# A change to a kernel

A Trainium2 kernel in raw Bass. Each change is traced through the code before it is run; then its result is given, and at the end why.

## The inputs

From the reference program:

~~~python
D_MODEL = 1024
BATCH = 1
SEQ = 1024
DEPTH = 2
SSM_HEADS = 16
SSM_HEAD_DIM = 64
SSM_INNER = SSM_HEADS * SSM_HEAD_DIM
SSM_GROUPS = 2
SSM_STATE = 128
SSM_CONV = 5
SSM_CHUNK = 128
SSM_XBC = SSM_INNER + 2 * SSM_GROUPS * SSM_STATE
POOL_WIDTH = D_MODEL
POOL_WINDOWS = (2, 4, 8, 16)
POOL_GROUP = POOL_WIDTH // len(POOL_WINDOWS)
EVEN_IN = SSM_INNER + SSM_XBC + 2 * SSM_HEADS + POOL_WIDTH
EVEN_MIX = SSM_INNER + POOL_WIDTH
ATT_HEADS = 8
ATT_HEAD_DIM = 64
ATT_BLOCK = 128
REL_BUCKETS = 32
REL_MAX_DIST = 128
FF = 2816
FF_CONV = 3
EPS = 1e-6
N_EVEN = (DEPTH + 1) // 2
N_ODD = DEPTH // 2
kernel_name = 'hybrid_ssd_pool_diffattn_encoder'
~~~

The reference program's inputs, by name, type and shape:

~~~text
x: float32 [1, 1024, 1024]
c: float32 [1, 1024]
norm_g: float32 [2, 4, 1024]
w_ada: float32 [2, 1024, 6144]
b_ada: float32 [2, 6144]
e_w_in: float32 [1, 1024, 3616]
e_conv_w: float32 [1, 5, 1536]
e_conv_b: float32 [1, 1536]
e_dt_bias: float32 [1, 2, 16]
e_a_log: float32 [1, 2, 16]
e_d_skip: float32 [1, 16]
e_ssm_norm: float32 [1, 1024]
e_pool_w: float32 [1, 4, 256, 256]
e_pool_scale: float32 [1, 1024]
e_w_out: float32 [1, 2048, 1024]
o_w_qkv: float32 [1, 1024, 3072]
o_lam_q1: float32 [1, 64]
o_lam_k1: float32 [1, 64]
o_lam_q2: float32 [1, 64]
o_lam_k2: float32 [1, 64]
o_subln: float32 [1, 128]
o_w_o: float32 [1, 1024, 1024]
rel_table: float32 [32, 8]
f_w_up: float32 [2, 1024, 5632]
f_conv_w: float32 [2, 3, 2816]
f_conv_b: float32 [2, 2816]
f_w_down: float32 [2, 2816, 1024]
~~~

## The kernel

This version passes the check below. Parts that the changes do not touch are left out, as marked.

~~~python
from contextlib import ExitStack
import numpy as np
import concourse.bass as bass
from concourse import mybir
P = 128
SEQ = 1024
D = 1024
KT = D // P
CH = SEQ // P
HALF = 512
SSM_HEADS, SSM_HEAD_DIM, SSM_GROUPS, SSM_STATE = 16, 64, 2, 128
HPG = SSM_HEADS // SSM_GROUPS
# ... lines 13 to 35 left out
def build(nc, io, out):
    ctx = ExitStack()
    with ctx:
# ... lines 39 to 42 left out
        def sem(name):
            return ctx.enter_context(nc.semaphore(name))
        X = at("x_res", 0, [P, KT, SEQ])
        Hh = at("h_hi", 32, [P, KT, SEQ], F32R)
# ... lines 47 to 49 left out
        w_hi = at("w_hi", 104, [P, 2, 1024], F32R)
# ... lines 51 to 95 left out
        pG = ctx.enter_context(nc.psum_tensor("psum_gemm", [P, 2, 1024], F32))
        pM = ctx.enter_context(nc.psum_tensor("psum_misc", [P, 2, 1024], F32))
# ... lines 98 to 108 left out
        s_hi, s_lo, s_used = sem("w_hi_done"), sem("w_lo_done"), sem("w_used")
# ... lines 110 to 148 left out
        def split_hi(act, u0, i=0):
# ... lines 150 to 153 left out
            act.activation(w_hi[:, s], w_raw[:, s], ACT.Copy).then_inc(s_hi, 1)
        def split_lo(dve, u0, i=0):
            s = u0 % 2
            dve.wait_ge(s_hi, u0 + 1 + 2 * i)
            dve.tensor_tensor(w_lo[:, s], w_raw[:, s], w_hi[:, s].bitcast(F32), ALU.subtract).then_inc(s_lo, 1)
        def gemm_tile(pe, u0, ps, nk=KT, cw=P, m=0, rh=None, rl=None, k_wait=None, ks=None):
            s = u0 % 2
            for k in ks or range(nk):
                if k_wait:
                    k_wait(k)
                wh = w_hi[:, s, k * cw + m * P:k * cw + m * P + P]
                wl = w_lo[:, s, k * cw + m * P:k * cw + m * P + P]
                for n in range(2):
                    o, c = ps[:, n * HALF:(n + 1) * HALF], slice(n * HALF, (n + 1) * HALF)
                    pe.matmul(o, wh, rh[:, k, c], start=(k == 0), stop=False)
                    pe.matmul(o, wh, rl[:, k, c], start=False, stop=False)
                for n in range(2):
                    o, c = ps[:, n * HALF:(n + 1) * HALF], slice(n * HALF, (n + 1) * HALF)
# ... lines 172 to 184 left out
            for k in range(KT):
                ready(k)
                if k >= 3:
                    act.wait_ge(s_addV, add_v[e] + k - 2)
                act.activation(sq[:, k % 2] if k else sq_sum[:], O[:, k], ACT.Square).then_inc(s_sq, 1)
        def o_square_dve(dve, e, k):
            dve.wait_ge(s_sq, KT * e + k + 1)
            if k >= 2:
                dve.wait_ge(s_addV, add_v[e] + k - 1)
            dve.tensor_tensor(sq_sum[:], sq_sum[:], sq[:, k % 2], ALU.add).then_inc(s_addV, 1)
        def x_squares_act(act, ready):
            for k in range(KT):
                ready(k)
                act.activation(O[:, k], X[:, k], ACT.Square).then_inc(s_sq, 1)
        def add_squares(eng, e, dst, src, added):
            eng.wait_ge(s_sq, KT * e + max(dst, src) + 1)
            eng.tensor_tensor(O[:, dst], O[:, dst], O[:, src], ALU.add).then_inc(added, 1)
        def sums_pe(pe, tile, first=True, last=True):
            for c in range(CH):
                mm = pe.matmul(pM[:, 1, c:c + 1], tile[:, c * P:(c + 1) * P], ones[:, 0:1],
                               start=(first and c == 0), stop=last, skip_group_check=True)
            if last:
                mm.then_inc(s_squ, 1)
        def rows_slot(e):
            return int(e == 5)
        def rows_pe(pe, e):
            pe.wait_ge(s_rs, e + 1)
            for c in range(CH):
                last = pe.matmul(pM[:, rows_slot(e), c * P:(c + 1) * P], rs[:, c:c + 1].to_broadcast([P, P]), ident[:],
                                 start=True, stop=True)
            last.then_inc(s_R, 1)
        def std_act(act, e):
            act.wait_ge(s_squ, e + 1)
            act.activation(std[:, 0:8], pM[:, 1, 0:8], ACT.Sqrt, bias=eps[:, 0:1], scale=1.0 / D).then_inc(s_std, 1)
        def rstd_dve(dve, e):
            dve.wait_ge(s_std, e + 1)
            dve.reciprocal(rs[:, 0:8], std[:, 0:8]).then_inc(s_rs, 1)
        def scale_dve(dve, e, src, a):
            dve.wait_ge(s_R, e + 1)
            for k in range(KT):
                dve.scalar_tensor_tensor(O[:, k], src[:, k], a(k), pM[:, rows_slot(e)], ALU.mult, ALU.mult).then_inc(s_t1, 1)
                yield k
        def res_v(e, k):
            return KT * (e // 2 - 1) + k + 1
        def shift_pe(pe, e, u, x):
            s = (u + x) % 2
            pe.wait_ge(s_lo, u + x + 1)
            for w in (w_hi, w_lo):
                for k in range(KT):
                    mm = pe.matmul(pG[:, 0, 2 * x:2 * x + 2], w[:, s, k * P:(k + 1) * P],
                                   bhl[:, e // 2 - 1, k], start=(w is w_hi and k == 0), stop=(w is w_lo and k == KT - 1),
                                   skip_group_check=True)
            mm.then_inc(s_used, 1)
        def shift_act(act, u):
            act.wait_ge(s_used, u + 2)
            act.activation(cv[:].rearrange("p x b -> p (x b)"), pG[:, 0, 0:4], ACT.Copy)
        def shift_dve(dve, e):
            dve.wait_ge(s_hf, KT * (e // 2 - 1) + 1)
            dve.tensor_tensor(c_in[:], cv[:, :, 0], cv[:, :, 1], ALU.add).then_inc(s_small, 1)
        def unnormed_pe(pe, e, dst):
            n = e // 2 - 1
            pe.wait_ge(s_wf, 32 * (n + 1))
            def unit(k, x):
                for h in range(2):
                    c = slice(h * HALF, (h + 1) * HALF)
                    mm = pe.matmul(dst(x)[:, c], w_f[:, x, k * P:(k + 1) * P], Hf[:, k, c], start=(k == 0), stop=(k == KT - 1))
                if x == 1:
                    mm.then_inc(s_pair, 1)
            for k in range(KT):
                pe.wait_ge(s_hf, KT * n + k + 1)
                unit(k, 0)
                if k == KT - 1:
                    rows_pe(pe, e + 1)
                unit(k, 1)
                if k == KT - 2:
                    pe.wait_ge(s_addV, add_v[e + 2])
                    sums_pe(pe, O[:, 0])
        def load_first(sp, e, u, srcs):
            sp.wait_ge(s_used, u)
            if e == 2:
# ... lines 265 to 270 stand in the diff
            if who == "pe":
                if e == 2:
# ... lines 273 to 283 stand in the diff
                    shift_act(eng, u)
                    for k in range(KT):
                        eng.wait_ge(s_resV, res_v(e, k))
                        eng.activation(Hf[:, k], X[:, k], ACT.Copy, scale=a(k)).then_inc(s_hf, 1)
                        eng.activation(O[:, k], X[:, k], ACT.Square).then_inc(s_sq, 1)
            elif who == "dve":
                rstd_dve(eng, e)
                for k in scale_dve(eng, e, O, g):
                    eng.wait_ge(s_t1, KT * e + k + 1)
                    eng.tensor_tensor(X[:, k], X[:, k], O[:, k], ALU.add).then_inc(s_resV, 1)
                if not last:
                    shift_dve(eng, e)
                    for k in range(1, KT):
                        if k > 1:
                            eng.wait_ge(s_addV, add_v[e + 1] + k - 1)
                        add_squares(eng, e + 1, 0, k, s_addV)
        def lo_pool(n):
            return LO_POOL if n < 2 else 0
        lo_base = [sum(KT - lo_pool(m) for m in range(n)) for n in range(6)]
        def norm(who, eng, e, src, a, b, between=None, after_first=None):
            between = between or (lambda eng: None)
            n = splits[e]
            np = lo_pool(n)
            def lo(k, done):
                eng.wait_ge(s_nh, KT * n + k + 1)
                if b and who == "pool":
                    eng.wait_ge(s_nt, k + 1)
                if b and who == "dve":
                    i = eng.scalar_tensor_tensor(Hl[:, k], O[:, k], b(k), Hh[:, k].bitcast(F32), ALU.add, ALU.subtract)
                else:
                    i = eng.tensor_tensor(Hl[:, k], O[:, k], Hh[:, k].bitcast(F32), ALU.subtract)
                i.then_inc(done, 1)
            if who == "pe":
                if np:
                    rows_pe(eng, e)
                between(eng)
            elif who == "act":
                std_act(eng, e)
                between(eng)
                for k in range(KT):
                    eng.wait_ge(s_t1, KT * e + k + 1)
                    if not np:
                        eng.wait_ge(s_pair, KT * (e // 2 - 1) + k + 1)
                    if b:
                        eng.activation(Hh[:, k], O[:, k], ACT.Identity, bias=b(k)).then_inc(s_nh, 1)
                        if 1 <= k <= np:
                            eng.wait_ge(s_nh, KT * n + k)
                            eng.activation(O[:, k - 1], O[:, k - 1], ACT.Identity, bias=b(k - 1)).then_inc(s_nt, 1)
                    else:
                        eng.activation(Hh[:, k], O[:, k], ACT.Copy).then_inc(s_nh, 1)
                    if k == 0 and after_first:
                        after_first(eng)
            elif who == "dve":
                rstd_dve(eng, e)
                between(eng)
                for k in scale_dve(eng, e, src, a):
                    if not np and k:
                        lo(k - 1, s_nlV)
                    if k == 1 and after_first:
                        after_first(eng)
                for k in range(np or KT - 1, KT):
                    lo(k, s_nlV)
                eng.wait_ge(s_nlV, lo_base[n + 1])
                if np:
                    eng.wait_ge(s_nlP, np * (n + 1))
            else:
                between(eng)
                for k in range(np):
                    lo(k, s_nlP)
        def normed(pe, e, also=None):
            n = splits[e]
            np = lo_pool(n)
            def wait(k):
                if k < np:
                    pe.wait_ge(s_nlP, np * n + k + 1)
                else:
                    pe.wait_ge(s_nlV, lo_base[n] + k - np + 1)
                if also:
                    also(k)
            return wait
# ... lines 364 to 409 left out
        def ada_pe(pe, b):
            pe.wait_ge(*ada_owner(b))
            if b >= ADA_START:
                r = b - ADA_START
                pe.matmul(pM[0:NR, 1, 512:768], pick[:, NR - 1 - r:2 * NR - 1 - r], ada_r[b % 2][:], start=(r == 0),
                          stop=(r == NR - 1), skip_group_check=True).then_inc(s_red, 1)
                return
            for m in range(2):
                last = pe.matmul(pM[:, 1, 512 + 2 * b + m:513 + 2 * b + m], ada_r[b % 2][:, m * P:(m + 1) * P],
# ... lines 419 to 447 left out
        def sp_program(sp):
# ... lines 449 to 469 left out
            for n in range(2):
                sp.dma_start(xin[:, :, n * HALF:(n + 1) * HALF],
                             io["x"][0].rearrange("(c p) d -> p c d", p=P)[:, :, n * HALF:(n + 1) * HALF]
# ... lines 473 to 561 left out
        def setup_pe(pe):
            pe.wait_ge(s_ident, 6)
            pe.wait_ge(s_par, 16 * 11)
            for t in range(4):
                last = pe.transpose(pM[:, 0, t * P:t * P + PR[t]], rows[0:PR[t], t, :], ident[0:PR[t], 0:PR[t]])
# ... lines 567 to 571 left out
            for n in range(4):
                pe.matmul(pG[0:8, n // 2, (n % 2) * HALF:(n % 2) * HALF + HALF], relt[:], onehot[:, n * HALF:(n + 1) * HALF],
# ... lines 574 to 595 left out
        def setup_dve(dve):
            dve.wait_ge(s_parT, 1)
            for t in range(4):
                dve.tensor_copy(par[:, t, 0:PR[t]], pM[:, 0, t * P:t * P + PR[t]]).then_inc(s_parC, 1)
# ... lines 600 to 608 left out
            for n in range(4):
                dve.wait_ge(s_f, n + 2)
                dve.tensor_scalar(frow[:, n * HALF:(n + 1) * HALF], pG[0:8, n // 2, (n % 2) * HALF:(n % 2) * HALF + HALF],
# ... lines 612 to 620 left out
        def ada_direct_pe(pe, b):
            w = ada_src(pe, b)
            for m in range(2):
                for k in range(KT):
                    last = pe.matmul(pM[:, 1, 512 + 2 * b + m:513 + 2 * b + m], w[:, k, m * P:(m + 1) * P], cs_c[:, k:k + 1],
# ... lines 626 to 636 left out
        def first_mods_dve(dve):
# ... lines 638 to 643 left out
            dve.tensor_tensor(mods[:, 0:16], pM[:, 1, 512:528], par[:, 0, 0:16], ALU.add).then_inc(s_mods, 1)
# ... lines 645 to 658 left out
        def inproj_pe(pe):
            def unit(u, hook=None):
                pe.wait_ge(s_lo, u + 1)
                ev_in_wait(pe, u)
                gemm_tile(pe, u, pG[:, u % 2], rh=Hh, rl=Hl, k_wait=hook).then_inc(s_used, 1)
            def pool_product(n):
                pe.wait_ge(s_pg, 2 * (n + 1))
                g = 3 - n
                for m in range(2):
                    for n in range(2):
# ... lines 669 to 671 left out
                        for k in range(2):
                            last = pe.matmul(pM[:, (q % 3) // 2, (q % 3) % 2 * HALF:(q % 3) % 2 * HALF + HALF],
                                             pool_w[:, 2 * g + k, m * P:(m + 1) * P],
                                             pg[:, k, n * HALF:(n + 1) * HALF], start=(k == 0), stop=(k == 1))
# ... lines 676 to 699 left out
        def inproj_act(act):
# ... lines 701 to 703 left out
            def yp_evac(q):
# ... lines 705 to 709 left out
                act.activation(t[:, m, n * HALF:(n + 1) * HALF],
                               pM[:, (q % 3) // 2, (q % 3) % 2 * HALF:(q % 3) % 2 * HALF + HALF], ACT.Copy,
# ... lines 712 to 754 left out
        def inproj_dve(dve):
# ... lines 756 to 800 left out
            dve.tensor_copy(ada_r[1][0:NR, :], pM[0:NR, 1, 512:768]).then_inc(s_mods, 1)
# ... lines 802 to 842 left out
        def split_O_act(act, n):
            for k in range(KT):
                if k in (0, LOAD_A):
                    act.wait_ge(s_ypl[k > 0], 16 * (n + 1))
                act.activation(Hh[:, k], O[:, k], ACT.Copy).then_inc(s_oh, 1)
        def split_O_dve(dve, n):
            for k in range(KT):
                dve.wait_ge(s_oh, KT * n + k + 1)
                dve.tensor_tensor(Hl[:, k], O[:, k], Hh[:, k].bitcast(F32), ALU.subtract).then_inc(s_ol, 1)
        def gemm8_pe(pe, u0, ev, k_wait=None):
            def body(i, s):
                pe.wait_ge(s_lo, u0 + s + 1 + 2 * i)
                gemm_tile(pe, u0 + s, pG[:, s], rh=Hh, rl=Hl, k_wait=k_wait if i is first else None
# ... lines 856 to 863 left out
        def outb_pe(pe):
            gemm8_pe(pe, U_OUTB, s_evb, lambda k: pe.wait_ge(s_ol, k + 1))
            pe.wait_ge(s_mods, 2)
            for m in range(2):
                mm = pe.transpose(pM[:, 0, m * NR:(m + 1) * NR], ada_r[1][0:NR, m * P:(m + 1) * P], ident[0:NR, 0:NR])
# ... lines 869 to 878 left out
        def outb_dve(dve):
# ... lines 880 to 883 left out
            for m in range(2):
                dve.tensor_tensor(mods[:, 16:96].rearrange("p (r m) -> p r m", m=2)[:, :, m], pM[:, 0, m * NR:(m + 1) * NR],
# ... lines 886 to 985 left out
        def ssd1_pe(pe):
            for c in range(CH):
# ... lines 988 to 993 left out
                if c == 3:
                    pe.wait_ge(s_sdl, 64)
                    for cc in range(CH):
                        last = pe.transpose(pM[:, 0, cc * 32:(cc + 1) * 32], dtT[:, cc * P:(cc + 1) * P],
# ... lines 998 to 1000 left out
            for c in range(CH):
                for g in range(2):
                    o = (c % 4) * 256 + g * P
                    last = pe.transpose(pM[:, c // 4, o:o + P], xbc[:, 8 + g, c * P:(c + 1) * P], ident[:])
# ... lines 1005 to 1013 left out
            for g in range(2):
                for c in range(CH):
                    cc = slice(c * P, (c + 1) * P)
                    last = pe.matmul(pM[:, g, cc], xbc[:, 8 + g, cc], xbc[:, 10 + g, cc], start=True, stop=True)
# ... lines 1018 to 1022 left out
        def ssd1_act(act):
# ... lines 1024 to 1034 left out
            for g in range(2):
                act.wait_ge(s_bt, g + 3)
                act.activation(Gm[:, g], pM[:, g], ACT.Copy)
            act.wait_ge(s_cs2, 2)
            act.activation(T2[0:32, :], pG[0:32, 1], ACT.Copy).then_inc(s_T2h, 1)
        def ssd1_dve(dve):
# ... lines 1041 to 1048 left out
            then(dve.tensor_tensor(v3, pM[:, 0, 0:256].rearrange("p (c h) -> p c h", c=CH),
# ... lines 1050 to 1067 left out
            for h in range(2):
                dve.tensor_copy(BS[:, 4 * h:4 * h + 4].rearrange("p c n -> p (c n)"), pM[:, h]).then_inc(s_bc, 1)
# ... lines 1070 to 1087 left out
        def diag_pe(pe):
            def y_of(h):
# ... lines 1090 to 1092 left out
                ps = pM[:, (h % 4) // 2, (h % 2) * HALF:(h % 2) * HALF + HALF]
# ... lines 1094 to 1097 left out
            for h in range(SSM_HEADS):
                for d in range(2):
# ... lines 1100 to 1102 left out
                    for n in range(2):
                        pe.matmul(pG[:, d, n * HALF:(n + 1) * HALF], selR[:, hd:hd + 1].to_broadcast([64, P]),
                                  T2[:, n * HALF:(n + 1) * HALF], start=True, stop=False)
                    for n in range(2):
                        o = pG[:, d, n * HALF:(n + 1) * HALF]
# ... lines 1108 to 1136 left out
        def diag_dve(dve):
            def evac(h):
                dve.wait_ge(s_y, h + 1)
                ps = pM[:, (h % 4) // 2, (h % 2) * HALF:(h % 2) * HALF + HALF].rearrange("p (c q) -> p c q", c=CH)
# ... lines 1141 to 1161 left out
        def off_pe(pe):
            for t in range(CH):
                for d in range(2):
                    c = t if d == 0 else CH - 1 - t
                    if t >= 1:
# ... lines 1167 to 1169 left out
                        for g in range(2):
                            last = pe.matmul(pM[:, d, g * HALF:(g + 1) * HALF], xbc[:, 10 + g, c * P:(c + 1) * P],
                                             st[:, d, g * HALF:(g + 1) * HALF], start=True, stop=True)
                        last.then_inc(s_off[d], 1)
                    if t < CH - 1:
                        pe.wait_ge(s_xw[d], t + 1)
                        for g in range(2):
                            last = pe.matmul(pG[:, d, g * HALF:(g + 1) * HALF], BS[:, c, g * P:(g + 1) * P],
                                             xw[:, d, g * HALF:(g + 1) * HALF], start=True, stop=True)
# ... lines 1179 to 1199 left out
        def off_dve(dve):
            for t in range(CH):
                for d in range(2):
                    c = t if d == 0 else CH - 1 - t
                    if t >= 1:
# ... lines 1205 to 1207 left out
                        dve.tensor_tensor(as_heads(tmp[:, d]), as_heads(pM[:, d]), heads_of(offE, c, d), ALU.mult
# ... lines 1209 to 1272 left out
        def ffn_pe(pe, L, u0):
            def up(t, uu, i):
# ... lines 1275 to 1277 left out
                gemm_tile(pe, uu, pG[:, 0], rh=Hh, rl=Hl).then_inc(s_used, 1)
                pe.wait_ge(s_lo, uu + 2 + 12 * i)
                pe.wait_ge(s_vev, n + 1 + 4 * i)
                gemm_tile(pe, uu + 1, pG[:, 1], rh=Hh, rl=Hl).then_inc(s_used, 1)
            def down(j, uu, i, nk, cw, base_t, base_up):
                nm = cw // P
                pe.wait_ge(s_lo, uu + 1 + 12 * i)
                for m in range(nm):
# ... lines 1286 to 1288 left out
                    last = gemm_tile(pe, uu, pM[:, t % 2], nk, cw, m, act_h, act_l, kw)
# ... lines 1290 to 1297 left out
            for k in range(KT):
                ready(k)
                for x in range(2):
                    if k == 0:
                        pe.wait_ge((s_gev, s_raw)[x], (22 * L + 2, 3 * L + 1)[x])
                    mm = gemm_tile(pe, u0 + 2 + x, pG[:, x], rh=Hh, rl=Hl, ks=(k,))
# ... lines 1304 to 1316 left out
        def ffn_next_act(act, u, i=0):
# ... lines 1318 to 1320 left out
            act.activation(w_hi[:, s], w_raw[:, s], ACT.Copy).then_inc(s_hi, 1)
# ... lines 1322 to 1372 left out
        def ffn_next_dve(dve, u, i=0):
            s = u % 2
            dve.wait_ge(s_hi, u + 1 + 12 * i)
            dve.tensor_tensor(w_lo[:, s], w_raw[:, s], w_hi[:, s].bitcast(F32), ALU.subtract).then_inc(s_lo, 1)
# ... lines 1377 to 1382 left out
        def ffn_dve(dve, L, u0):
            def up(t, slot, uu, i, first=False):
# ... lines 1385 to 1387 left out
                if first:
                    dve.tensor_tensor(gp[:, 1:1 + SEQ], gp[:, 1:1 + SEQ], pM[:, 0], ALU.mult).then_inc(s_small, 1)
                    dve.wait_ge(s_raw, 3 * L + 1)
                    dve.tensor_tensor(v_raw[:], v_raw[:], pM[:, 0], ALU.mult).then_inc(s_small, 1)
# ... lines 1392 to 1415 left out
            def down(j, uu, i, cw, base_t, base_dn, squares=False):
                nm = cw // P
                for m in range(nm):
# ... lines 1419 to 1423 left out
                    if base_dn:
                        dve.wait_ge(s_dev[t % 2], 24 * L + (base_t + t) // 2 + 1 + 4 * i)
                        dve.tensor_tensor(O[:, t], O[:, t], pM[:, t % 2], ALU.add).then_inc(s_dev[t % 2], 1)
                    else:
                        dve.tensor_copy(O[:, t], pM[:, t % 2]).then_inc(s_dev[t % 2], 1)
# ... lines 1429 to 1451 left out
        qk = [[at(f"{n}{x}_{i}", (AR, 0)[i] + 4 * j, [P, SEQ], F32R)
# ... lines 1453 to 1496 left out
        def bank(h, j, n):
            if h:
                return pG[:, 0, HALF:2 * HALF]
            return (pG[:, 1], pG[:, 0], pM[:, 0])[j][:, n * HALF:(n + 1) * HALF]
# ... lines 1501 to 1505 left out
        def mms_pe(pe, h, j, n, i0, i1):
            s = (U_ATT + 3 * h + j) % 2
            ps = bank(h, j, n)
            c = slice(n * HALF, (n + 1) * HALF)
            for i in range(i0, i1):
                k, x = i // 3, i % 3
                w = (w_hi, w_hi, w_lo)[x][:, s, k * P:(k + 1) * P]
                mm = pe.matmul(ps, w, (Hh, Hl, Hh)[x][:, k, c], start=(i == 0), stop=(i == 23))
# ... lines 1514 to 1525 left out
        def att_first_dve(dve):
            for j in range(2):
                dve.wait_ge(s_raw, 1 + j + 1)
                dve.tensor_tensor(t_kq[j][:], t_kq[j][:], pM[:, 1], ALU.mult).then_inc(s_small, 1)
# ... lines 1530 to 1534 left out
        def att_pe(pe):
# ... lines 1536 to 1554 left out
            def scores(g):
# ... lines 1556 to 1562 left out
                for n in range(2):
                    for x, (q, k) in enumerate(((qh, kh), (ql, kh), (qh, kl))):
                        for m in range(2):
                            r = slice(64 * m, 64 * m + 64)
                            mm = pe.matmul(pM[:, m, n * HALF:(n + 1) * HALF], q[r, b * P:(b + 1) * P],
                                           k[r, n * HALF:(n + 1) * HALF], start=(x == 0), stop=(x == 2))
# ... lines 1569 to 1622 left out
        def att_act(act):
            def kq_hi(h, j, n):
                group_done(act, h, j, n)
                c = slice(n * HALF, (n + 1) * HALF)
                act.activation(qk[h % 2][(2, 0)[j]][:, c], bank(h, j, n), ACT.Copy, scale=(1.0, -ATT_DH ** -0.5)[j]
                               ).then_inc(s_kqh, 1)
            def v_copy(h, n):
# ... lines 1630 to 1634 left out
                act.activation(v_t[:, n * HALF:(n + 1) * HALF], bank(h, 2, n), ACT.Copy).then_inc(s_vt, 1)
# ... lines 1636 to 1710 left out
        def o_hi(act, k):
            act.wait_ge(s_ord[k == 6], 16)
            act.activation(Hh[:, k], o_raw[:, k], ACT.Copy).then_inc(s_oh, 1)
        def att_dve(dve):
            def kq_lo(h, j, n):
                c = slice(n * HALF, (n + 1) * HALF)
# ... lines 1717 to 1720 left out
            def add_bias(g):
                h, b = g // CH, g % CH
                for m in range(2):
# ... lines 1724 to 1731 left out
                    dve.tensor_tensor_reduce(out=t, in0=pM[:, m],
# ... lines 1733 to 1795 left out
        def o_lo(dve, k):
            dve.wait_ge(s_oh, KT + k + 1)
            dve.tensor_tensor(Hl[:, k], o_raw[:, k], Hh[:, k].bitcast(F32), ALU.subtract).then_inc(s_ol, 1)
# ... lines 1799 to 1826 left out
        def wo_pe(pe):
            pe.wait_ge(s_add, 2 * NB)
            def unit(j, ks):
# ... lines 1830 to 1833 left out
                return gemm_tile(pe, U_WO + j, pM[:, j % 2], rh=Hh, rl=Hl, ks=ks,
# ... lines 1835 to 1844 left out
        def wo_act(act):
            act.wait_ge(s_oT, ATT_HEADS)
            act.activation(Hh[:, LAST], pG[:, 1], ACT.Copy, scale=nlam[:, 4:5]).then_inc(s_oh, 1)
# ... lines 1848 to 1852 left out
        def wo_dve(dve):
            dve.wait_ge(s_oh, 2 * KT)
            dve.scalar_tensor_tensor(Hl[:, LAST], pG[:, 1], nlam[:, 4:5], Hh[:, LAST].bitcast(F32), ALU.mult, ALU.subtract
                                     ).then_inc(s_ol, 1)
            for j in range(8):
                dve.wait_ge(s_used, U_WO + j + 1)
                dve.tensor_copy(O[:, j], pM[:, j % 2]).then_inc(s_eva, 1)
# ... lines 1860 to 1933 left out
        def _(sp):
# ... lines 1935 to 1937 left out
        def _(pe):
            program("pe", pe)
        @block.scalar
        def _(act):
            program("act", act)
        @block.vector
        def _(dve):
            program("dve", dve)
        @block.gpsimd
        def _(pool):
# ... lines 1948 to 1978 left out
~~~

## The check

Each version is built for the chip and then run in the instruction-level simulator with its race detector on. The run must end, and the outputs must be finite and agree with the reference within bounds. A version can fail by a data race, a semaphore race, a deadlock, NaN or inf, wrong values, a read of memory that it has not written, or a refusal by the build. The simulator fills memory that was never written with NaN and refuses most reads of bytes that still belong to an earlier tile.

## Change 1, to the kernel above

~~~diff
--- before.py
+++ after.py
@@ -265,6 +265,10 @@
                 sp.wait_ge(s_eva, 8)
             for x in range(2):
                 sp.dma_start(w_f[:, x, :].rearrange("p (k c) -> p k c", k=KT), srcs[x]).then_inc(s_wf, 16)
+        def keep_clock_pe(pe, e, n):
+            o = (pM if e == 2 else pG)[:, 1, HALF:]
+            for _ in range(n):
+                pe.matmul(o, w_hi[:, 0, 0:P], Hh[:, 0, 0:HALF], start=True, stop=True)
         def residual(who, eng, e, g, a=None, u=None):
             last = e == 8
             n = KT * (e // 2 - 1)
@@ -273,11 +277,14 @@
                     eng.wait_ge(s_eva, 7)
                 if not last:
                     shift_pe(eng, e, u, 0)
+                keep_clock_pe(eng, e, 8)
                 eng.wait_ge(s_addV, add_v[e + 1])
                 sums_pe(eng, sq_sum)
+                keep_clock_pe(eng, e, 3)
                 rows_pe(eng, e)
                 if not last:
                     shift_pe(eng, e, u, 1)
+                    keep_clock_pe(eng, e, 8)
             elif who == "act":
                 std_act(eng, e)
                 if not last:
~~~

### Trace

1. Hunk 1 adds `keep_clock_pe`: n matmuls into `pM[:, 1, HALF:]` when e == 2, otherwise `pG[:, 1, HALF:]`. Each reads `w_hi[:, 0, 0:P]` and `Hh[:, 0, 0:HALF]` and increments nothing. Hunk 2 calls it with 8 before the s_addV wait, with 3 between `sums_pe` and `rows_pe`, and with 8 after `shift_pe(..., 1)` when not last.

2. Legality: lhsT is [128,128] and rhs is [128,512], both F32R in SBUF. The output is 512 fp32 = 2048 bytes, one bank, starting at byte 2048 of slot 1. The tensors `w_hi`, `Hh`, `pM` and `pG` all exist. Nothing here is refused on the printed lines.

3. Does the PSUM target disturb the sums? `sums_pe` writes `pM[:, 1, c:c+1]`, columns 0 to 7, the first bank of slot 1. The e == 2 target is the second bank of that slot. `start=True` clears bits only in its own 2 KiB bank. `rows_pe` uses `pM[:, 0]` for e = 2, 4, 6, 8. The sum group is therefore untouched.

4. Is an old reader of that bank still active? At e == 2 the adaptive values in `pM[0:NR, 1, 512:768]` were copied with an s_mods increment, and `outb_pe` has `pe.wait_ge(s_mods, 2)`. Its later transposes use `pM[:, 0]`. The out projection fills `pG[:, s]`, which explains avoiding pG there. At e == 6, `wo_act` and `wo_dve` read `pG[:, 1]` to build `Hh[:, LAST]` and `Hl[:, LAST]`; the last k of the product needs those values. At e == 4 and 8, down products use `pM[:, t % 2]`, with the pG up values consumed earlier. `shift_act` reads `pG[:, 0, 0:4]`, a different bank. No PSUM conflict appears.

5. First call's operands: `Hh[:, 0]` is left from the preceding product. ScalarE next passes `std_act`, which waits for `s_squ >= e + 1`. That increment comes from `sums_pe`, behind the 8 matmuls, and matmuls complete in program order. Residual writes on ScalarE are therefore behind this call.

6. Second call, 3 matmuls: ScalarE may now pass `std_act`. Its next printed action is `shift_act`, waiting for `s_used >= u + 2`. `shift_pe(..., 1)` provides that after the 3 matmuls. For e == 8 there is no shift and no later residual write by ScalarE. This call closes too.

7. Third call, 8 matmuls: they are issued after the increment `mm.then_inc(s_used, 1)` inside `shift_pe(..., 1)`. ScalarE can pass `shift_act` as soon as that increment lands. It then waits on `s_resV` and writes `Hf[:, 0]`. The resV chain comes from DVE: s_R from `rows_pe`, then s_t1, then the add. `rows_pe` also precedes the 8 matmuls. Neither wait covers them.

8. Does `Hf[:, 0]` share bytes with `Hh[:, 0]`? The declaration is left out. `norm` on ScalarE, when np is 0, executes `eng.wait_ge(s_pair, KT * (e // 2 - 1) + k + 1)` immediately before writing `Hh[:, k]`. s_pair is incremented by `unit(k, 1)`, whose matmul is the last to read `Hf[:, k]`. The source `O[:, k]` already has its own s_t1 wait. A per-k wait for readers of Hf before writing Hh[:, k] has a purpose if both names are the same storage. X at 0 and Hh at 32 KiB, each 32 KiB, also make a separate third buffer costly. The evidence is strong, though not a printed address.

9. Numbers at e = 2, k = 0: s_used reaches u + 2, s_R reaches 3, s_t1 reaches 17, and s_resV reaches res_v(2, 0) = 1. ScalarE writes `Hf[:, 0]` with s_hf becoming 1. PE may still be reading `Hh[:, 0, 0:512]` in its keep-clock matmuls. The later PE wait on `s_hf >= 1` in `unnormed_pe` orders PE after ScalarE, never ScalarE after these reads. This is a write-after-read race; a middle k = 4 touches other bytes, and k = 7 likewise. It recurs at e = 4 and 6.

10. Weight slot 0 after the same call: both shift units have released their slots through s_used. If a following split precedes the next `std_act`, it could overwrite `w_hi[:, 0]` during the reads. Splits placed after that `std_act` are covered by `sums_pe` in `unnormed_pe`. The placement is in left-out lines, so this remains open.

11. The dummy results are never consumed, so wrong values are unlikely, and no semaphore count changes, so no deadlock arises. The leading forecast is an unordered ScalarE write of `Hf[:, 0]` against the third call's read of `Hh[:, 0]`, resting on the inferred overlap. The w_hi reuse is a second, weaker exposure.

Verdict before the run: it fails with a data race (chance of passing: 22 in 100).

### Result

The version failed with a data race.

~~~text
RaceCondition: Single-core race (core 0)
WRITE(w_hi_54) without proper synchronization with prior op READ(w_hi_54) which is PE instruction #2909, but this WRITE is only synchronized with PE instructions through #2888.
Prior Instruction I-3659 :  PE Matmult out=[dt.float32@psum_misc_set+1536:[[2048, 128], [1, 512]]] in=[dt.float32r@h_hi_50_set:[[8192, 128], [1, 512]], dt.float32r@w_hi_54_set:[[2048, 128], [1, 128]]] start_tensor_calc=True stop_tensor_calc=True tile_size=(128, 128) tile_position=(0, 0) 
Current Instruction I-13570 : ACT Activation wait:S[w_used]>=45 out=[dt.float32r@w_hi_54_set:[[2048, 128], [1, 1024]]] in=[dt.float32@w_raw_53_set:[[2048, 128], [1, 1024]], 0, 1, 0] func=ActivationFunctionType.Copy  update:S[w_hi_done]++1
~~~

## Trying a fix

Step 10 left this open: ScalarE's `w_hi` write waits only for `w_used` 45, which covers PE through #2888, while dummy read #2909 comes later. `psum_misc` at offset 1536 means e == 2. Every call needs operands nobody rewrites; `ident`, which `rows_pe` still reads at e == 8, also removes step 9's `Hh` exposure.

~~~diff
--- before.py
+++ after.py
@@ -268,6 +268,7 @@
         def keep_clock_pe(pe, e, n):
             o = (pM if e == 2 else pG)[:, 1, HALF:]
-            for _ in range(n):
-                pe.matmul(o, w_hi[:, 0, 0:P], Hh[:, 0, 0:HALF], start=True, stop=True)
+            for i in range(4 * n):
+                c = i % 4 * P
+                pe.matmul(o[:, c:c + P], ident[:], ident[:], start=True, stop=True)
         def residual(who, eng, e, g, a=None, u=None):
             last = e == 8
~~~

The dummy matmuls no longer read `w_hi` or `Hh`, so neither buffer's next writer can race with them. `ident` serves as a full 128-column operand in `rows_pe`, and four blocks per count keep 512 streamed columns. The PSUM banks and all semaphore counts stay as they were. What remains is a hidden reader of the target bank in left-out lines, chiefly at e == 4 or 6; that risk looks small. Chance of passing: 85 in 100.

The patched version passed the check.

The pass shows that, with the dummy matmuls' reads of `w_hi` and `Hh` gone, nothing else in the change fails the check. Only the read of `w_hi` was reported, and the patch removes both reads at once, so the pass does not show that the read of `Hh` was a fault. The patched version was not run on a chip. It cures the fault without new waits and keeps all three calls, but issues four times as many matmuls, on other data. "Every call needs operands nobody rewrites" is too strong: reads ordered before the next write would do. "Step 9's `Hh` exposure" rests on a guessed overlap.

## Why change 1 failed

The code's rule is that `s_used` frees a weight slot when the unit that owns it ends. Before the change, each printed PE read of a slot belonged to such a unit, so the increment covered it. The extra matmuls own no unit and increment nothing.

The dummy read comes 21 PE instructions after the last one that the write is ordered behind. If that one carries the awaited increment, the third call is unlikely: after a release by `shift_pe(..., 1)` it spans only 8 matmuls, and after an earlier one at least 43 come first (8 + 8 + 3 + 8 + 16). The first or second call is likely. The parity of `u` and the place of the split are left out.

PE and ScalarE run independently, so the overlap can occur on a chip. But the dummy product is unused and a read cannot alter the ScalarE write, so the printed code shows no harm to the output; only the checker objects.

The trace in hindsight. The forecast of a data race was right. Its leading cause was not the reported one: step 9 chose `Hf[:, 0]` against `Hh[:, 0]`. Step 10 raised w_hi reuse, but only for the third call, and step 11 ranked it "a second, weaker exposure"; that buffer was the one reported. Steps 5 and 6 tested only residual writes, not a split waiting on an earlier `s_used`. Step 6's "This call closes too" is therefore unsupported, and likely false for one of those two calls. Step 8's shared storage is a guess that the runs do not settle; the race built on it was not reported, and the patched version cannot have it, since its dummy matmuls do not read `Hh`. Steps 8 and 10 rested on left-out lines.

To carry over. When filler matmuls are added that read a rotating weight slot, compare each read with the semaphore increment that frees that slot, including releases before the call: a read issued after that increment is not covered by it and needs some other ordering before the slot's next write.
